# A change to a kernel

A Trainium2 kernel in raw Bass. Each change is traced through the code before it is run; then its result is given, and at the end why.

## The inputs

From the reference program:

~~~python
D_MODEL = 1024
BATCH = 1
SEQ = 256
DEPTH = 1
GRID_W = 64
CTX_LEN = 256
HEAD_DIM = 64
N_Q_HEADS = 8
N_KV_HEADS = 2
Q_PER_KV = N_Q_HEADS // N_KV_HEADS
ATTN_WIDTH = N_Q_HEADS * HEAD_DIM
KV_WIDTH = N_KV_HEADS * HEAD_DIM
WINDOW = 128
BLOCK = 128
ROPE_BASE = 10000.0
ROPE_PAIRS = HEAD_DIM // 4
CONV_WIDTH = D_MODEL // 2
CONV_K = 3
PEER_HEADS = 8
PEER_KEY_DIM = 256
PEER_N_KEYS = 128
PEER_N_EXPERTS = PEER_N_KEYS * PEER_N_KEYS
PEER_TOPK = 16
PEER_CHUNK = 128
N_MOD = 6
EPS = 1e-6
NEG_INF = -1e30
PROJ_SIZES = (ATTN_WIDTH, KV_WIDTH, KV_WIDTH, CONV_WIDTH, CONV_WIDTH, CONV_WIDTH, D_MODEL, D_MODEL)
PROJ_WIDTH = sum(PROJ_SIZES)
PROJ_SPLITS = tuple(int(s) for s in np.cumsum(PROJ_SIZES)[:-1])
KV_START = ATTN_WIDTH
KV_END = ATTN_WIDTH + 2 * KV_WIDTH
DEPTH_2 = 2
N_HEADS = 16
N_KV_HEADS_2 = 4
ROT_DIM = HEAD_DIM // 4
ROPE_THETA = 500000.0
MOBA_BLOCK = 256
MOBA_TOPK = 3
MOBA_QCHUNK = 32
D_FF = 2816
CONV_W = 3
N_A = DEPTH_2 // 2
N_B = DEPTH_2 - N_A
def setup_inputs(seed=0):
    out = dict(first_inputs(seed))
    for name, value in second_inputs(seed + 1).items():
        if name != "x":
            out[name + "_2"] = value
    return out
def setup_inputs(seed=0):
    import zlib
    import numpy as np
    out = dict(_drawn_inputs(seed))
    spreads = {}
    factors = {'attn_sink': 8.0,
     'attn_norm_2': 8.0,
     'kv_norm_2': 8.0,
     'sinks_b_2': 61.225,
     'ffn_norm_2': 4.712,
     'conv_b_2': 8.0,
     'final_norm_2': 8.316}
    for name, (base, spread) in spreads.items():
        noise = np.random.default_rng([zlib.crc32(name.encode()), seed]).standard_normal(out[name].shape)
        drawn = base * np.exp(spread * noise) if base else spread * noise
        out[name] = jnp.asarray(drawn.astype(out[name].dtype))
    for name, factor in factors.items():
        out[name] = (out[name] * factor).astype(out[name].dtype)
    return out
~~~

## The kernel

This version passes the check below. Parts that the changes do not touch are left out, as marked.

~~~python
from contextlib import ExitStack
import numpy as np
import concourse.bass as bass
from concourse import mybir
F32 = mybir.dt.float32
F32R = mybir.dt.float32r
U32 = mybir.dt.uint32
I32 = mybir.dt.int32
ALU = mybir.AluOpType
ACT = mybir.ActivationFunctionType
AX = mybir.AxisListType
P = 128
T = 256
TB = T // P
D = 1024
KT = D // P
# ... lines 17 to 28 left out
DOT_TILES = list(range(2 * KT, 3 * KT)) + list(range(4 * KT, 5 * KT)) + list(range(3 * KT, 4 * KT)) + list(range(5 * KT, 6 * KT))
# ... lines 30 to 38 left out
FF_TILES = D_FF // P
FF_STEPS = FF_TILES // 2
CONV_W = 3
LAYERS = 2
SLOTS = 3
CHUNK = 2048
# ... lines 45 to 57 left out
C_MEAN = C_ONES + P
C_FREQ = C_MEAN + P
C_EPS = C_FREQ + 1
# ... lines 61 to 68 left out
C_END = C_MASK + 10 * P
ALIGN = 8
V_C = 0
V_BMOD = 16
# ... lines 73 to 76 left out
V_KVN = V_CONV1 + CONV_W * CONV_TILES
V_FINAL2 = V_KVN + KT
# ... lines 79 to 82 left out
V_END = V_CONVW + LAYERS * CONV_W * 2 * FF_TILES
# ... lines 84 to 88 left out
        quarter, half = HD // 4, HD // 2
# ... lines 90 to 117 left out
        self.eng, self.sem, self.n = eng, sem, 0
        self.before = 0
# ... lines 120 to 133 left out
def build(nc, a, out):
    ctx = ExitStack()
    with ctx:
        def sb(name, shape, dt=F32):
            return ctx.enter_context(nc.sbuf_tensor(name, shape, dt))
        def sem(name):
            return ctx.enter_context(nc.semaphore(name))
        const = sb("const", [P, C_END])
        vcol = sb("vcol", [P, V_END])
# ... lines 143 to 149 left out
        c_row = sb("c_row", [P, D])[:, :]
# ... lines 151 to 154 left out
        rcol = sb("rcol", [P, TB])[:, :]
# ... lines 156 to 158 left out
        (wlow,) = over(("wlow", [P, SLOTS, CHUNK], F32R))
        wring = sb("wring", [P, SLOTS, CHUNK])
        head_sc, hits = over(("head_sc", [P, TB, PEER_HEADS, 2 * N_KEYS], F32), ("hits", [P, 2, TOPK, TOPK], F32))
        whigh = sb("whigh", [P, SLOTS, CHUNK], F32R)
        g_high, g_low = over(("g_high", [P, FF_TILES, T], F32R), ("g_low", [P, FF_TILES, T], F32R))
# ... lines 164 to 168 left out
        xT = sb("xT", [P, KT, T])
        hT = sb("hT", [P, KT, T])
        cT = sb("cT", [P, KT, T])
        a_high, a_low = over(("a_high", [P, KT, T], F32R), ("a_low", [P, KT, T], F32R))
        tok_a = sb("tok_a", [P, TB, D])
        tok_b = sb("tok_b", [P, TB, D])
# ... lines 175 to 178 left out
        lowered = sb("lowered", [P, 2, TB, 8])
        expsum = sb("expsum", [P, 2, TB, 8])
        sinkexp = sb("sinkexp", [P, 2, TB, 8])
        inverse = sb("inverse", [P, TB, 8])
        tmp = sb("tmp", [P, 2, 2 * T])
        diag = sb("diag", [P, DIAGS, P])
        coef = sb("coef", [P, 4])
# ... lines 186 to 195 left out
        experts = sb("experts", [P, TB, CHOSEN], U32)
        share = sb("share", [P, TB, CHOSEN])
        dots = sb("dots", [P, TB, CHOSEN])
# ... lines 199 to 204 left out
        banks = ctx.enter_context(nc.psum_tensor("banks", [P, 8, 512], F32))
# ... lines 206 to 217 left out
        v2 = arena[:, 2 * KT * T:3 * KT * T].rearrange("p (b n) -> p b n", b=TB)
# ... lines 219 to 225 left out
        ring += [t[:, :, :].rearrange("p b d -> p (b d)") for t in (tok_a, tok_b)]
        keysT = cT[:, :, :].rearrange("p k t -> p (k t)").rearrange("p (h n) -> p h n", n=P)
        mod_sum = spare[:, 0:len(MODS_DVE) * 2 * WIDE].rearrange("p (n s w) -> p n s w", n=len(MODS_DVE), s=2)
        dot_tiles = [region(4, 56 * T), region(4, 60 * T), hT[:, 0:4, :], hT[:, 4:8, :]]
        dot_tiles = [t.rearrange("p k t -> p (k t)") for t in dot_tiles]
        z_high, z_low = c_high[:, 0:4, :], c_low[:, 0:4, :]
        o_high, o_low = c_high[:, 4:8, :], c_low[:, 4:8, :]
        mod_early = [arena[:, i * CHUNK:(i + 1) * CHUNK].rearrange("p (k n) -> p k n", k=KT) for i in range(MODS_EARLY)]
# ... lines 234 to 239 stand in the diff
        averaging = const[:, C_MEAN:C_MEAN + P]
        ident_in, const_in = sem("ident_in"), sem("const_in")
        vec_in, more_in = sem("vec_in"), sem("more_in")
        x_in, ctx_in, keys_in = sem("x_in"), sem("ctx_in"), sem("keys_in")
        landed = [sem(f"landed{s}") for s in range(SLOTS)]
        cond_ready = sem("cond_ready")
        norm_squares, norm_sums, norm_root = sem("norm_squares"), sem("norm_sums"), sem("norm_root")
        gain_ready, ratio_ready = sem("gain_ready"), sem("ratio_ready")
        scale_ready, x_scaled = sem("scale_ready"), sem("x_scaled")
# ... lines 249 to 262 left out
        w_rounded, w_split = sem("w_rounded"), sem("w_split")
# ... lines 264 to 268 left out
        final_ready = sem("final_ready")
# ... lines 270 to 276 left out
        x_part = sem("x_part")
# ... lines 278 to 286 left out
        acc_ready, acc_turned, acc_read = sem("acc_ready"), sem("acc_turned"), sem("acc_read")
        proj2_made, proj2_read = sem("proj2_made"), sem("proj2_read")
        rot2_made, roped2 = sem("rot2_made"), sem("roped2")
        dup2_made, dup2_read = sem("dup2_made"), sem("dup2_read")
        wo_made, wo_read = sem("wo_made"), sem("wo_read")
        gate_made, value_made = sem("gate_made"), sem("value_made")
        gate_begun, value_begun = sem("gate_begun"), sem("value_begun")
# ... lines 294 to 300 stand in the diff
        group_count = [0]
        quad_count = [0, 0]
        finish_count = [0]
        TURN, WEIGH, BACK = 2, 4, 6
        FIRST_SLOT = 10
        def attention_plan(which):
            heads, each = ((HEADS_1, 2), (HEADS_2, 4), (HEADS_2, 4))[which]
# ... lines 308 to 310 left out
            for half in range(heads // 8):
                for qb in range(TB):
# ... lines 313 to 323 left out
            if which == 0:
                plan.update(q=q1, k=lambda h: kdup1[:, h // 4, :], v=v1, vcol=lambda h: (h // 4) * HD, o=o1)
            elif which == 1:
                plan.update(q=q2, k=lambda h: k2[:, h // 2, :], v=v2, vcol=lambda h: h * HD, o=o2)
            else:
                plan.update(q=q2, k=lambda h: kdup2[:, h // 4, :], v=v2, vcol=lambda h: (h // 4) * HD, o=o2)
# ... lines 330 to 346 left out
            else:
                plan["at"] = {FIRST_SLOT + 2 * n: g for n, g in enumerate(groups)}
                plan["slots"] = max(plan["at"]) + BACK + 2
                for slot in range(plan["slots"]):
# ... lines 351 to 398 left out
        for l in range(LAYERS):
# ... lines 400 to 406 left out
            wo_chunks.append([add(chunk_of((a["w_o_a_2"], a["w_o_b_2"])[l], i), (wo_made, 4 * l + i + 1))
                              for i in range(4)])
            first = splits
            up0 = l * 2 * FF_STEPS
            gate = add(chunk_of(a["w_up_2"], up0), (gate_made, l * FF_STEPS + 1))
            value = add(chunk_of(a["w_up_2"], up0 + FF_STEPS), (value_made, l * FF_STEPS + 1))
            slots = [gate["slot"], value["slot"], len_of_ring[0] % SLOTS]
            ffn_plan.append(dict(slots=slots, fills=[fills[slots[0]] - 1, fills[slots[1]] - 1, fills[slots[2]]],
                                 split=first))
            len_of_ring[0] += 2
            fills[slots[0]] += FF_STEPS
            fills[slots[1]] += FF_STEPS - 1
            fills[slots[2]] += FF_STEPS - 1
            splits += 3 * FF_STEPS - 2
# ... lines 421 to 427 left out
        def ffn_split(l, kind, i, last=False):
            base = 2 * ffn_plan[l]["split"]
            if kind == "down":
                return base + 4 + 6 * i + (0 if last else 4)
            return base + (0 if kind == "gate" else 2) + (6 * i - 2 if not isinstance(i, int) or i > 0 else 0)
        block = ctx.enter_context(nc.Block())
        @block.sync
        def _(sp):
            held = [None] * SLOTS
            def load(slot, src, used):
                if held[slot] is not None:
                    sp.wait_ge(*held[slot])
                sp.dma_start(wring[:, slot, :], src).then_inc(landed[slot], 16)
                held[slot] = used
            def load_mod(i):
                sp.dma_start(mod_early[i].rearrange("p k n -> p (k n)"), chunk_of(a["w_mod"], i)).then_inc(mod_in[i], 16)
            for i in range(3):
                load_mod(i)
            sp.dma_start(xT[:, :, :].rearrange("p k t -> p (k t)"), a["x"]).then_inc(x_in, 16)
            load_mod(3)
            sp.dma_start(c_row, a["c_rows"]).then_inc(c_row_in, 16)
            for i in range(4, MODS_EARLY):
                load_mod(i)
            sp.dma_start(cT[:, :, :].rearrange("p k t -> p (k t)"), a["ctx"]).then_inc(ctx_in, 16)
# ... lines 452 to 455 left out
            sp.dma_start(const[:, C_EARLY:], a["const"][:, C_EARLY:]).then_inc(const_in, 16)
            for l in range(LAYERS + 1):
                while at < len(chunks):
                    c = chunks[at]
                    if c is in_chunks[5]:
                        sp.wait_ge(h_ready, normed(1))
                        sp.dma_start(cT[:, :, :].rearrange("p k t -> p (k t)"), a["peer_sub_keys"]).then_inc(keys_in, 16)
                    if c is proj2_chunks[0][0]:
                        sp.wait_ge(row_in[(ROWS - 1) % RING], 16 * ((ROWS - 1) // RING + 1))
                    load(c["slot"], c["src"], c["used"])
                    at += 1
                    if l < LAYERS and c["used"][0] is value_made:
                        break
                if l == LAYERS:
                    break
                f0, slots = l * FF_STEPS, ffn_plan[l]["slots"]
                def ffn_up(i):
                    for s, made in ((0, gate_made), (1, value_made)):
                        cols = a["w_up_2"][bass.ds(i * P + (2 * l + s) * FF_STEPS * P, P), :]
                        load(slots[s], cols, (made, i + (f0 + 1)))
                def ffn_down(i, slot=slots[2]):
                    rows = a["w_down_2"][bass.ds(i * P + l * FF_STEPS * P, P), :]
                    load(slot, rows, (down_made, i + (f0 + 1)))
                ffn_up(1)
                ffn_down(0)
                with sp.Fori(2, FF_STEPS) as i:
                    held[slots[0]], held[slots[1]] = (gate_made, i + f0), (value_made, i + f0)
                    held[slots[2]] = (down_made, i + (f0 - 1))
                    ffn_up(i)
                    ffn_down(i - 1)
                held[slots[0]], held[slots[1]] = (gate_made, f0 + FF_STEPS), (value_made, f0 + FF_STEPS)
# ... lines 487 to 493 stand in the diff
        def _(pe):
            high_low = ((a_high, a_low), (c_high, c_low), (f_high, f_low))
            def passes(dst, w, x, k, first, last, w_moves=False):
                (wh, wl), (xh, xl) = w, x
                for n, (l, r) in enumerate(((wh, xh), (wh, xl), (wl, xh))):
                    if w_moves:
                        l, r = r, l
                    mm = nc.tensor.matmul(dst, l(k), r(k), start=first and n == 0, stop=last and n == 2)
                return mm
            def tile_pair(bank, c, operand, coming=None, only=(0, 1), columns=0):
                for j in only:
                    if columns % 2 == 0:
                        half = j if c["kts"] == KT else columns // 2
                        if j == 0 or c["kts"] == KT:
                            pe.wait_ge(w_split, 2 * c["split"] + half + 1)
                    at = (columns + j) * P
                    wh, wl = (t[:, c["slot"], :].rearrange("p (k n) -> p k n", k=c["kts"])[:, :, at:at + P]
                              for t in (whigh, wlow))
                    for k in range(c["kts"]):
                        if coming is not None and j == only[0] and k % 2 == 0:
                            pe.wait_ge(coming[0], coming[1] + k // 2 + 1)
                        mm = passes(banks[:, bank, j * T:(j + 1) * T],
                                    (lambda k: wh[:, k, :], lambda k: wl[:, k, :]),
# ... lines 517 to 528 left out
            def token_major(dst, c, operand, tb, lo, width):
                for k in range(KT):
                    mm = passes(dst, tuple((lambda k, t=t: t[:, c["slot"], :].rearrange("p (k n) -> p k n", k=KT)
                                            [:, k, lo:lo + width]) for t in (whigh, wlow)),
                                tuple((lambda k, t=t: t[:, k, tb * P:(tb + 1) * P]) for t in operand),
# ... lines 534 to 536 left out
            norms = 0
            def norm_sum(src=hT):
                nonlocal norms
                for k in range(KT):
                    if k % 2 == 0:
                        pe.wait_ge(norm_squares, (norms * KT + k) // 2 + 1)
                    mm = nc.tensor.matmul(norm_bank(norms), averaging, src[:, k, :], start=(k == 0),
                                          stop=(k == KT - 1))
                mm.then_inc(norm_sums, 1)
                norms += 1
            def scale_columns(which):
                pe.wait_ge(scale_ready, which + 1)
                for b in range(TB):
# ... lines 550 to 552 left out
            def mod_turn(p):
                pe.wait_ge(mod_row_read, p + 1)
                for j in range(2):
                    t = 2 * MODS_PE[p] + j
                    mm = nc.tensor.transpose(banks[:, 7, 2 * t:2 * t + 2], mod_row[:, p % 2, j * P:(j + 1) * P],
                                             ident[0:2, 0:2])
# ... lines 559 to 586 left out
            pe.wait_ge(norm_squares, KT)
            norm_sum(ctx_squares)
            def key_value(j, half):
                c = in_chunks[0]
                wh, wl = (t[:, c["slot"], :].rearrange("p (k n) -> p k n", k=KT)[:, :, half * P:(half + 1) * P]
                          for t in (whigh, wlow))
                pe.wait_ge(w_split, 2 * c["split"] + half + 1)
# ... lines 594 to 641 left out
                        mm = nc.tensor.matmul(banks[:, g["bank"], (h % 8) * HD:(h % 8 + 1) * HD],
                                              probsT[:, e % 4, b * P:(b + 1) * P],
                                              plan["v"][:, kb, plan["vcol"](h):plan["vcol"](h) + HD],
                                              start=(kb == 0), stop=(kb == blocks - 1))
# ... lines 646 to 653 left out
            def attention(which):
                plan = plans[which]
                groups = plan["groups"]
                def wo_part(g, half):
# ... lines 658 to 660 left out
                    for j in range(2):
                        pe.wait_ge(w_split, 2 * c["split"] + j + 1)
# ... lines 663 to 684 left out
                for g in range(4):
                    if g == 3:
                        wo_part(3, 0)
                    wo_part(g, 1).then_inc(wo_made, 1)
# ... lines 689 to 763 left out
            def turn_h2(g):
                if g >= 2:
                    pe.wait_ge(h2_read, g - 1)
                for j in range(4):
                    kt = 4 * (g % 2) + j
# ... lines 769 to 785 left out
            def turn_back(b):
# ... lines 787 to 789 left out
                for g in range(2):
                    for j in range(4):
                        kt = 4 * g + j
                        mm = nc.tensor.transpose(banks[:, g, j * P:(j + 1) * P], peer_acc[:, b, kt * P:(kt + 1) * P],
                                                 ident)
                    mm.then_inc(acc_turned, 1)
            for n in range(ROWS):
                b, k = divmod(n, CHOSEN)
                pe.wait_ge(diag_ready, n + 1)
                for half in range(2):
                    mm = nc.tensor.matmul(banks[:, 2 + 2 * b + half, :], diag[:, n % DIAGS, :],
                                          ring[n % RING][:, D + half * 512:D + (half + 1) * 512],
# ... lines 802 to 815 left out
            for l in range(LAYERS):
                pending = []
                def rotate():
# ... lines 819 to 825 left out
                    nc.tensor.matmul(banks[:, 3 + r % 2, :], const[:, C_ROT2:C_ROT2 + P], raw[:, r % 2, :],
                                     start=True, stop=True).then_inc(rot2_made, 1)
                    r += 1
                for (kind, c), chunk in zip(proj2[l], proj2_chunks[l]):
# ... lines 830 to 837 left out
                    if kind == "v":
                        pe.wait_ge(w_split, 2 * chunk["split"] + 2)
                        if c == 0:
                            scale_columns(l)
                        for b in range(TB):
# ... lines 843 to 846 left out
                    if norm is not None and norm != 5:
                        norm_sum()
                        if l == 0:
                            norm_sum(cT)
# ... lines 851 to 855 left out
                if l == 1:
                    pe.wait_ge(roped2, 9)
                    pe.wait_ge(rcol_read, 2)
                    for kv in range(KV_HEADS_2):
                        nc.tensor.matmul(banks[:, 6 + kv // 2, (kv % 2) * T:(kv % 2 + 1) * T],
                                         const[:, C_DUP + (kv % 2) * P:C_DUP + (kv % 2 + 1) * P], k2[:, kv // 2, :],
# ... lines 862 to 866 left out
                slots, f0 = ffn_plan[l]["slots"], l * FF_STEPS
                def ffn_up(i, first=False):
                    for s, made, taken in ((0, gate_made, gate_taken), (1, value_made, value_taken)):
                        if not (first and l == 0):
                            pe.wait_ge(taken, i + f0)
                        for j in range(2):
                            pe.wait_ge(w_split, ffn_split(l, ("gate", "value")[s], i) + (j + 1))
                            wh, wl = (t[:, slots[s], :].rearrange("p (k n) -> p k n", k=KT)[:, :, j * P:(j + 1) * P]
                                      for t in (whigh, wlow))
                            for k in range(KT):
                                if first and s == 0 and j == 0 and k % 2 == 0:
                                    pe.wait_ge(h_ready, normed((3, 6)[l], k + 2))
                                mm = passes(banks[:, 4 + s, j * T:(j + 1) * T],
                                            (lambda k: wh[:, k, :], lambda k: wl[:, k, :]),
                                            (lambda k: f_high[:, k, :], lambda k: f_low[:, k, :]), k, k == 0,
                                            k == KT - 1)
# ... lines 883 to 895 stand in the diff
                                                      w[:, t * P:(t + 1) * P], g,
# ... lines 897 to 925 stand in the diff
            act.dma_start(const[:, 0:C_EARLY], a["const"][:, 0:C_EARLY]).then_inc(ident_in, 16)
            act.dma_start(vcol[:, P:], a["vectors"][:, P:V_END]).then_inc(more_in, 16)
            act.dma_start(sinks, a["vectors"][:, V_END:]).then_inc(more_in, 16)
            act.dma_start(posi, a["positions_2"]).then_inc(more_in, 16)
            def copy(dst, src):
                return nc.scalar.activation(dst, src, ACT.Copy)
            def flat(v):
                return v.rearrange("p k t -> p (k t)")
            def round_weights(slot, kts, landed_value):
# ... lines 935 to 937 left out
                for src, dst in zip(half_views(slot, kts, wring), half_views(slot, kts, whigh)):
# ... lines 939 to 944 left out
            norms = 0
            def square(src, ready, count, step=1, dst=hT):
                nonlocal norms
                if norms >= 1:
                    act.wait_ge(norm_sums, norms)
                for g in range(4):
                    act.wait_ge(ready, count + (g + 1) * step)
                    nc.scalar.activation(dst[:, 2 * g:2 * g + 2, :], src[:, 2 * g:2 * g + 2, :],
                                         ACT.Square).then_inc(norm_squares, 1)
                norms += 1
            def sqrt(norm):
                act.wait_ge(norm_sums, norm + 1)
                nc.scalar.activation(root[:, norm % 2, :], norm_bank(norm), ACT.Sqrt,
                                     bias=const[:, C_EPS:C_EPS + 1]).then_inc(norm_root, 1)
            def square_x(norm):
                square(xT, x_part, 0)
                sqrt(norm)
            def round_gained(part, gain, high):
                for g in range(4):
                    act.wait_ge(x_part, part + g + 1)
                    for k in (2 * g, 2 * g + 1):
                        ins = nc.scalar.activation(high[:, k, :], xT[:, k, :], ACT.Copy, scale=gain[:, k:k + 1])
                    ins.then_inc(h_rounded, 1)
            def columns_out(which):
                act.wait_ge(rcol_made, which + 1)
                copy(rcol, banks[:, 7, 0:TB]).then_inc(rcol_read, 1)
# ... lines 971 to 976 left out
            nc.scalar.activation(csil[:, :, :].rearrange("p k s -> p s k"),
                                 vcol[:, V_C:V_C + 16].rearrange("p (s k) -> p s k", s=2), ACT.Silu).then_inc(cond_ready, 1)
            for p in range(ROWS_1):
                if p == 1:
                    square(xT, x_in, 16, step=0)
# ... lines 982 to 986 left out
                if p == 5:
                    act.wait_ge(mod_rows, 1)
                    square(cT, ctx_in, 16, step=0, dst=ctx_squares)
                rows_out(p)
            round_next()
            def shift(dst, count, group, which, high=None):
                for k in range(KT):
                    act.wait_ge(scaled, count + k + 1)
                    ins = nc.scalar.activation(dst[:, k, :], dst[:, k, :], ACT.Identity,
                                               bias=mod[:, group * KT + k, which:which + 1])
# ... lines 997 to 1004 left out
            shift(hT, 0, 0, 0, a_high)
            round_next()
            sqrt(1)
            shift(cT, KT, 0, 1, c_high)
# ... lines 1009 to 1014 left out
            def exps(g):
                width = g["blocks"] * P
                act.wait_ge(max_ready, g["n"] + 1)
                for j, h in enumerate(g["heads"]):
                    part = scores[:, g["n"] % 2, j * width:(j + 1) * width]
                    nc.scalar.activation(part, part, ACT.Exp, bias=lowered[:, g["half"], g["qb"], h % 8:h % 8 + 1],
                                         accum_out=expsum[:, g["half"], g["qb"], h % 8:h % 8 + 1]
# ... lines 1022 to 1105 left out
            def scores_out(h):
                act.wait_ge(ps_made, h + 1)
                copy(head_sc[:, :, h, :], banks[:, 4 + h % 2, :].rearrange("p (b n) -> p b n", b=TB)).then_inc(ps_read, 1)
# ... lines 1109 to 1127 left out
            def spread(n):
# ... lines 1129 to 1135 left out
                nc.scalar.activation(c, dot, ACT.Copy, scale=share[:, b, k:k + 1]).then_inc(coef_ready, 1)
# ... lines 1137 to 1139 left out
                nc.scalar.activation(diag[:, n % DIAGS, :], ident, ACT.Copy, scale=c).then_inc(diag_ready, 1)
# ... lines 1141 to 1162 left out
            for l in range(LAYERS):
                if l == 0:
# ... lines 1165 to 1168 left out
                    square(xT, x_part, 4)
                    norms += 1
                    for g in range(4):
                        for k in (2 * g, 2 * g + 1):
                            ins = nc.scalar.activation(cT[:, k, :], xT[:, k, :], ACT.Square,
                                                       scale=vcol[:, V_FINAL1 + k:V_FINAL1 + k + 1])
                        ins.then_inc(norm_squares, 1)
# ... lines 1176 to 1178 left out
                    nc.scalar.activation(root[:, 0, :], root[:, 0, :], ACT.Sqrt,
                                         bias=const[:, C_EPS:C_EPS + 1]).then_inc(norm_root, 1)
                else:
                    round_gained(12, vcol[:, V_KVN:V_KVN + KT], f_high)
                    square(xT, x_part, 12)
                    round_gained(12, vcol[:, V_ATTN + KT:V_ATTN + 2 * KT], a_high)
                    sqrt(6)
                    round_next()
                for n, (kind, c) in enumerate(proj2[l]):
# ... lines 1188 to 1191 left out
                    if kind == "v":
                        for b in range(TB):
                            ins = nc.scalar.activation(v2[:, b, c * WIDE:(c + 1) * WIDE],
                                                       banks[:, m % 3, b * WIDE:(b + 1) * WIDE], ACT.Copy,
                                                       scale=rcol[:, b:b + 1])
# ... lines 1197 to 1211 left out
                round_gained(8 + 8 * l, vcol[:, V_FFN + l * KT:V_FFN + (l + 1) * KT], f_high)
                square(xT, x_part, 8 + 8 * l)
                sqrt(5 + 2 * l)
                f0, fill, slots = l * FF_STEPS, ffn_plan[l]["fills"], ffn_plan[l]["slots"]
                bias0 = V_CONVB + l * 2 * FF_TILES
                tap0 = V_CONVW + (l * CONV_W + 2) * 2 * FF_TILES
                def begin(i, s, first):
                    taken, begun = ((gate_taken, gate_begun), (value_taken, value_begun))[s]
                    if not first:
                        act.wait_ge(ff_ready, i + f0)
                        act.sem_inc(act_pass, 1)
                    act.wait_ge(taken, i + (f0 + 1))
                    act.sem_inc(act_pass, 1)
                    for j in range(2):
                        t = i * 2 + (s * FF_TILES + j)
                        ins = nc.scalar.activation(cbuf[:, s, j, :], ubuf[:, s, j, :], ACT.Identity, bias=vcol[:, bass.ds(t + bias0, 1)],
                                                   scale=vcol[:, bass.ds(t + tap0, 1)])
                    ins.then_inc(begun, 1)
                def ffn(i, first=False, last=False):
                    begin(i, 0, first)
                    if not last:
                        round_weights(slots[0], KT, (i + (fill[0] + 2)) * 16)
                    begin(i, 1, first)
                    act.wait_ge(gate_done, i + (f0 + 1))
                    nc.scalar.activation(silu, tmp[:, 0, :], ACT.Silu).then_inc(silu_ready, 1)
                    if not last:
                        round_weights(slots[1], KT, (i + (fill[1] + 2)) * 16)
                    act.wait_ge(g_made, i + (f0 + 1))
                    act.sem_inc(act_pass, 1)
                    copy(g_high[:, bass.ds(i * 2, 2), :], cbuf[:, 1, :, :]).then_inc(g_rounded, 1)
                    if last:
                        round_weights(slots[0], 2, (fill[0] + FF_STEPS + 1) * 16)
                    else:
                        round_weights(slots[2], 2, (i + (fill[2] + 1)) * 16)
                ffn(0, first=(l == 0))
                with act.Fori(1, FF_STEPS - 1) as i:
                    ffn(i)
# ... lines 1249 to 1262 stand in the diff
                if n == 0:
                    pool.wait_ge(mod_rows, ROWS_1)
                if n == 2:
                    pool.wait_ge(h_ready, normed(1, 0))
                if n >= 4:
                    pool.wait_ge(tile_used, n - 3)
                pool.dma_start(dot_tiles[n % 4], a["w_mod_t"][(tile - 2 * KT) * P:(tile - 2 * KT + 1) * P, :]
                               ).then_inc(tile_in[n % 4], 16)
            for n in range(ROWS):
                b, k = divmod(n, CHOSEN)
                if n % TOPK == 0:
                    pool.wait_ge(chosen, n // TOPK + 1)
                if n >= RING:
                    pool.wait_ge(row_used, n - RING + 1)
                nc.gpsimd.indirect_dma_start(
# ... lines 1278 to 1283 stand in the diff
            def flat(v):
                return v.rearrange("p k t -> p (k t)")
            V = nc.vector
            def angles():
                ang, turns = tmp[:, 0, 0:T], tmp[:, 1, 0:T]
                dve.wait_ge(const_in, 16)
                dve.wait_ge(more_in, 48)
                step.link(V.tensor_scalar(sinks, sinks, -1.0, None, ALU.mult))
                step.link(V.tensor_copy(turns, posi))
                step.link(V.tensor_scalar(ang, turns, const[:, C_FREQ:C_FREQ + 1], None, ALU.mult))
                step.link(V.tensor_scalar(turns, ang, float(1 / (2 * np.pi)), None, ALU.mult))
# ... lines 1295 to 1301 left out
                V.tensor_scalar(tmp[:, 0, T:2 * T], turns, -1.0, float(np.pi / 2), ALU.mult, ALU.add).then_inc(angles_ready, 1)
            split_next = iter(to_split)
            def low_weights(slot, kts, count):
                for j, (w, high, low) in enumerate(zip(*(half_views(slot, kts, t) for t in (wring, whigh, wlow)))):
                    dve.wait_ge(w_rounded, count + (j + 1))
                    V.tensor_tensor(low, w, high.bitcast(F32), ALU.subtract).then_inc(w_split, 1)
# ... lines 1308 to 1313 left out
            def norm_inverse(i):
                dve.wait_ge(norm_root, i + 1)
                step.link(V.reciprocal(rstd[:, i % 2, :], root[:, i % 2, :]))
            def scale(dst, src, i, gain, ready, pairs=None, norm=None):
                def low(g):
                    dve.wait_ge(h_rounded, normed(norm, 2 * g + 2))
                    sl = slice(2 * g, 2 * g + 2)
# ... lines 1321 to 1328 left out
            def low_gained(norm, gain, high, low):
                for g in range(4):
                    dve.wait_ge(h_rounded, normed(norm, 2 * g + 2))
                    for k in (2 * g, 2 * g + 1):
                        ins = V.scalar_tensor_tensor(out=low[:, k, :], in0=xT[:, k, :], scalar=gain[:, k:k + 1],
                                                     in1=high[:, k, :].bitcast(F32), op0=ALU.mult, op1=ALU.subtract)
                    ins.then_inc(h_ready, 1)
            def modulation(first, last):
                bias = vcol[:, V_BMOD + first:V_BMOD + last].unsqueeze(2).to_broadcast([P, last - first, 2])
                return V.tensor_tensor(mod[:, first:last, :],
                                       banks[:, 7, 2 * first:2 * last].rearrange("p (t s) -> p t s", s=2), bias, ALU.add)
            def gains(n, group, which, norm):
                return V.scalar_tensor_tensor(out=gain1[:, n, :], in0=mod[:, group * KT:(group + 1) * KT, which],
                                              scalar=1.0, in1=vcol[:, norm:norm + KT], op0=ALU.add, op1=ALU.mult)
# ... lines 1343 to 1374 left out
            scale(hT, xT, 0, gain1[:, 0, :], scaled, (a_high, a_low), 0)
            low_next()
            norm_inverse(1)
            scale(cT, cT, 1, gain1[:, 1, :], scaled, (c_high, c_low), 1)
# ... lines 1379 to 1383 left out
            def dot_tile():
# ... lines 1385 to 1387 left out
                V.tensor_tensor_reduce(out=w, in0=w, in1=c_row, scale=1.0, scalar=0.0, op0=ALU.mult, op1=ALU.add,
                                       accum_out=mod[:, DOT_TILES[n], 0:1]).then_inc(tile_used, 1)
# ... lines 1390 to 1454 left out
                    V.tensor_tensor(sinkexp[:, g["half"], g["qb"], :], lowered[:, g["half"], g["qb"], :],
                                    sinks[:, g["sink0"]:g["sink0"] + 8], ALU.subtract).then_inc(sink_shifted, 1)
# ... lines 1457 to 1549 left out
                        V.tensor_tensor(sinkexp[:, g["half"], g["qb"], :], lowered[:, g["half"], g["qb"], :],
                                        sinks[:, g["sink0"]:g["sink0"] + 8], ALU.subtract).then_inc(sink_shifted, 1)
# ... lines 1552 to 1609 left out
            for g in range(4):
# ... lines 1611 to 1616 left out
                ins.then_inc(x_part, 1)
# ... lines 1618 to 1623 left out
            dve.wait_ge(x_part, 4)
# ... lines 1625 to 1721 left out
            def dot_product(n):
                b, k = divmod(n, CHOSEN)
                dve.wait_ge(row_in[n % RING], 16 * (n // RING + 1))
                V.tensor_tensor_reduce(out=ring[n % RING][:, 0:D], in0=ring[n % RING][:, 0:D], in1=h2tok[:, b, :],
                                       scale=1.0, scalar=0.0, op0=ALU.mult, op1=ALU.add,
                                       accum_out=dots[:, b, k:k + 1]).then_inc(dot_ready, 1)
            def turned_in(b):
                for g in range(2):
                    dve.wait_ge(acc_turned, 2 * b + g + 1)
                    for j in range(4):
# ... lines 1732 to 1736 left out
                        if b == TB - 1 and j % 2:
                            ins.then_inc(x_part, 1)
# ... lines 1739 to 1770 left out
            def both_norms():
                norm_inverse(3)
                step.link(V.tensor_tensor(turn[:, 0, :], rstd[:, 1, :], rstd[:, 1, :], ALU.mult))
                dve.wait_ge(norm_sums, 5)
# ... lines 1775 to 1778 left out
                dve.sem_inc(scale_ready, 1)
            def x_out():
                dve.wait_ge(norm_squares, 20)
                for k in range(KT):
                    ins = V.scalar_tensor_tensor(out=xT[:, k, :], in0=xT[:, k, :],
                                                 scalar=vcol[:, V_FINAL1 + k:V_FINAL1 + k + 1], in1=rstd[:, 1, :],
# ... lines 1785 to 1789 left out
            for l in range(LAYERS):
# ... lines 1791 to 1793 left out
                else:
                    low_gained(4, vcol[:, V_KVN:V_KVN + KT], f_high, f_low)
                    low_gained(5, vcol[:, V_ATTN + KT:V_ATTN + 2 * KT], a_high, a_low)
                    low_next()
                    norm_inverse(6)
                    dve.sem_inc(scale_ready, 1)
# ... lines 1800 to 1819 left out
                for g in range(4):
                    dve.wait_ge(wo_made, 4 * l + g + 1)
                    ins = V.tensor_tensor(flat(xT[:, 2 * g:2 * g + 2, :]), banks[:, g, :],
                                          flat(xT[:, 2 * g:2 * g + 2, :]), ALU.add)
                    ins.then_inc(x_part, 1)
                    if g < 3:
                        low_next()
                low_gained((3, 6)[l], vcol[:, V_FFN + l * KT:V_FFN + (l + 1) * KT], f_high, f_low)
                norm_inverse(5 + 2 * l)
                over_tiles = rstd[:, 1, :].unsqueeze(1).to_broadcast([P, 2, T])
                f0, slots = l * FF_STEPS, ffn_plan[l]["slots"]
                STEP = 4
                def take(i, s):
                    made, taken = ((gate_made, gate_taken), (value_made, value_taken))[s]
                    dve.wait_ge(made, i + (f0 + 1))
                    V.tensor_tensor(ubuf[:, s, :, :], banks[:, 4 + s, :].rearrange("p (j t) -> p j t", j=2), over_tiles,
                                    ALU.mult).then_inc(taken, 1)
                def taps(i, s, count):
                    begun, done = ((gate_begun, gate_done), (value_begun, value_done))[s]
                    dve.wait_ge(begun, i + (f0 + 1))
                    for back in (1, 2):
                        tap0 = V_CONVW + (l * CONV_W + 2 - back) * 2 * FF_TILES + s * FF_TILES
                        for j in range(2):
                            ins = V.scalar_tensor_tensor(
                                out=cbuf[:, s, j, back:T], in0=ubuf[:, s, j, 0:T - back],
                                scalar=vcol[:, bass.ds(i * 2 + (tap0 + j), 1)], in1=cbuf[:, s, j, back:T],
# ... lines 1846 to 1851 left out
                def ffn(i, last=False):
# ... lines 1853 to 1855 left out
                    if not last:
                        low_weights(slots[0], KT, ffn_split(l, "gate", i + 1))
                    take(i, 1)
                    taps(i, 1, count)
                    dve.wait_ge(value_done, i + (f0 + 1))
                    dve.wait_ge(silu_ready, i + (f0 + 1))
                    value = cbuf[:, 1, :, :].rearrange("p j t -> p (j t)")
                    V.tensor_tensor(value, value, silu, ALU.mult).then_inc(g_made, 1)
                    if not last:
                        low_weights(slots[1], KT, ffn_split(l, "value", i + 1))
                    dve.wait_ge(g_rounded, i + (f0 + 1))
                    low_pair(g_low[:, bass.ds(i * 2, 2), :], cbuf[:, 1, :, :],
                             g_high[:, bass.ds(i * 2, 2), :]).then_inc(ff_ready, 1)
                    low_weights(slots[0 if last else 2], 2, ffn_split(l, "down", i, last))
                ffn(0)
                with dve.Fori(1, FF_STEPS - 1) as i:
                    ffn(i)
# ... lines 1873 to 1890 stand in the diff
             v["conv_w_2"]]
    rows, at = [], 0
    for part, end in zip(order, [8, V_BMOD, V_N1, V_N2, V_FINAL1, V_CONV1, V_KVN, V_FINAL2, V_FINAL2 + KT, V_ATTN, V_FFN,
                                 V_CONVB, V_CONVB + LAYERS * 2 * FF_TILES, V_CONVW, V_END]):
        rows.append(np.zeros((end - at, P), np.float32) if part is None else part.reshape(end - at, P))
        at = end
    sinks = np.concatenate([v["attn_sink"][0], v["sinks_b_2"][0]])
    return np.ascontiguousarray(np.concatenate([np.concatenate(rows).T, np.tile(sinks, (P, 1))], axis=1))
def feature_major(x):
    return np.ascontiguousarray(x.reshape(T, KT, P).transpose(2, 1, 0)).reshape(P, KT * T)
# ... lines 1901 to 1904 left out
def column_chunks(w, width):
    w = w.reshape(-1, w.shape[-2] // P, P, w.shape[-1] // width, width)
    return np.ascontiguousarray(w.transpose(0, 3, 2, 1, 4)).reshape(-1, CHUNK)
def row_chunks(w):
    w = w.reshape(-1, 2, P, D)
    return np.ascontiguousarray(w.transpose(0, 2, 1, 3)).reshape(-1, CHUNK)
def kernel(**inputs):
    import concourse.bacc as bacc
    from concourse.bass_utils import run_bass_kernel_spmd as run
    nc = bacc.Bacc("TRN2", target_bir_lowering=False, num_devices=1)
# ... lines 1915 to 1920 stand in the diff
    arrays["peer_sub_keys"] = np.ascontiguousarray(
        inputs["peer_sub_keys"][0].reshape(2 * PEER_HEADS, N_KEYS, P).transpose(2, 0, 1)).reshape(P, 2 * PEER_HEADS * N_KEYS)
    arrays["positions_2"] = np.ascontiguousarray(np.tile(inputs["positions_2"], (P, 1)))
    for name, width in COLUMN_CHUNKS.items():
        arrays[name] = column_chunks(arrays[name], width)
    arrays["w_down_2"] = row_chunks(arrays["w_down_2"])
    arrays["peer_uv"] = np.concatenate([inputs["peer_u"][0], inputs["peer_v"][0]], axis=1)
    aps, feed = {}, {}
    for name, v in arrays.items():
        feed[f"in_{name}"] = v
        aps[name] = nc.dram_tensor(f"in_{name}", v.shape, mybir.dt.from_np(v.dtype), kind="ExternalInput").ap()
    out = nc.dram_tensor("out_x", (1, T, D), F32, kind="ExternalOutput").ap()
# ... lines 1933 to 1935 left out
~~~

## The check

Each version is built for the chip and then run in the instruction-level simulator with its race detector on. The run must end, and the outputs must be finite and agree with the reference within bounds. A version can fail by a data race, a semaphore race, a deadlock, NaN or inf, wrong values, a read of memory that it has not written, or a refusal by the build. The simulator fills memory that was never written with NaN and refuses most reads of bytes that still belong to an earlier tile.

## Change 1, to the kernel above

~~~diff
--- before.py
+++ after.py
@@ -234,6 +234,7 @@
         ctx_squares = region(KT, 0)
         kv_turned = arena[:, 32 * T:34 * T]
         h2tok = scores
+        final_rows, row_squares = tok_b[:, 0, :], tok_b[:, 1, :]
         peer_acc = hT[:, :, :].rearrange("p (b k) t -> p b (k t)", b=TB)
         ident = const[:, C_IDENT:C_IDENT + P]
         ones = const[:, C_ONES:C_ONES + P]
@@ -294,7 +295,11 @@
         gate_done, value_done = sem("gate_done"), sem("value_done")
         silu_ready, ff_ready = sem("silu_ready"), sem("ff_ready")
         down_made = sem("down_made")
-        out_turned, out_read, out_stored = sem("out_turned"), sem("out_read"), sem("out_stored")
+        final_rows_in, x_rows_made = sem("final_rows_in"), sem("x_rows_made")
+        rows_squared, rows_gained = sem("rows_squared"), sem("rows_gained")
+        row_mean = sem("row_mean")
+        row_root, row_inverse = sem("row_root"), sem("row_inverse")
+        out_half, out_stored = sem("out_half"), sem("out_stored")
         dve_step, act_pass = sem("dve_step"), sem("act_pass")
         def mask(first, blocks):
             return const[:, C_MASK + first * P:C_MASK + (first + blocks) * P]
@@ -487,7 +492,7 @@
                 held[slots[2]] = (down_made, f0 + FF_STEPS - 1)
                 ffn_down(FF_STEPS - 1, slots[0])
             for b in range(TB):
-                sp.wait_ge(out_read, 2 * (b + 1))
+                sp.wait_ge(out_half, 2 * (b + 1))
                 sp.dma_start(out[0, b * P:(b + 1) * P, :], tok_a[:, b, :]).then_inc(out_stored, 16)
             sp.wait_ge(out_stored, 16 * TB)
         @block.tensor
@@ -883,13 +888,16 @@
                         mm.then_inc(made, 1)
                         if first and s == 0:
                             norm_sum()
+                def down_pair(i, kk, last):
+                    pe.wait_ge(w_split, ffn_split(l, "down", i, last) + (kk + 1))
+                    weights = (t[:, slots[0 if last else 2], :].rearrange("p (k n) -> p k n", k=2)[:, kk, :]
+                               for t in (whigh, wlow))
+                    return tuple(weights), tuple(t[:, bass.ds(i * 2 + kk, 1), :].rearrange("p a t -> p (a t)")
+                                                 for t in (g_high, g_low))
                 def ffn_down(i, first=False, last=False):
                     pe.wait_ge(ff_ready, i + (f0 + 1))
                     for kk in range(2):
-                        pe.wait_ge(w_split, ffn_split(l, "down", i, last) + (kk + 1))
-                        wh, wl = (t[:, slots[0 if last else 2], :].rearrange("p (k n) -> p k n", k=2)[:, kk, :]
-                                  for t in (whigh, wlow))
-                        gh, gl = (t[:, bass.ds(i * 2 + kk, 1), :].rearrange("p a t -> p (a t)") for t in (g_high, g_low))
+                        (wh, wl), (gh, gl) = down_pair(i, kk, last)
                         for t in range(KT):
                             for n, (w, g) in enumerate(((wh, gh), (wh, gl), (wl, gh))):
                                 mm = nc.tensor.matmul(banks[:, t // 2, (t % 2) * T:(t % 2 + 1) * T],
@@ -897,29 +905,47 @@
                                                       start=(first and t % 2 == 0 and kk == 0 and n == 0),
                                                       stop=(last and kk == 1 and n == 2), skip_group_check=True)
                     mm.then_inc(down_made, 1)
+                def x_by_rows():
+                    for b in range(TB):
+                        for k in range(KT):
+                            nc.tensor.matmul(banks[:, 2 * b + k // 4, (k % 4) * P:(k % 4 + 1) * P],
+                                             xT[:, k, b * P:(b + 1) * P], ident, start=(k % 4 == 0), stop=False,
+                                             skip_group_check=True)
+                def down_rows(i, b, kk, last):
+                    (wh, wl), (gh, gl) = down_pair(i, kk, last)
+                    for g, w in ((gh, wh), (gh, wl), (gl, wh)):
+                        for half in range(2):
+                            mm = nc.tensor.matmul(banks[:, 2 * b + half, :], g[:, b * P:(b + 1) * P],
+                                                  w[:, half * 512:(half + 1) * 512], start=False,
+                                                  stop=(last and kk == 1), skip_group_check=True)
+                    return mm
+                def ffn_down_rows(i, last=False):
+                    pe.wait_ge(ff_ready, i + (f0 + 1))
+                    if last:
+                        for b in range(TB):
+                            for kk in range(2):
+                                mm = down_rows(i, b, kk, last)
+                            mm.then_inc(x_rows_made, 1)
+                        return
+                    for kk in range(2):
+                        for b in range(TB):
+                            mm = down_rows(i, b, kk, last)
+                    mm.then_inc(down_made, 1)
                 ffn_up(0, True)
                 ffn_up(1)
-                ffn_down(0, True)
-                with pe.Fori(2, FF_STEPS) as i:
-                    ffn_up(i)
-                    ffn_down(i - 1)
-                ffn_down(FF_STEPS - 1, False, True)
-            def turn_out(g):
-                for j in range(4):
-                    kt = 4 * (g % 2) + j
-                    pe.wait_ge(final_ready, kt + 1)
-                    mm = nc.tensor.transpose(banks[:, g, j * P:(j + 1) * P], cT[:, kt, (g // 2) * P:(g // 2 + 1) * P],
-                                             ident)
-                mm.then_inc(out_turned, 1)
-            turn_out(0)
-            pe.wait_ge(norm_squares, 4 * (norms + 1))
-            for b in range(TB):
-                for k in range(KT):
-                    mm = nc.tensor.matmul(banks[:, 7, b:b + 1], hT[:, k, b * P:(b + 1) * P], averaging[:, 0:1],
-                                          start=(k == 0), stop=(k == KT - 1))
-            mm.then_inc(norm_sums, 1)
-            for g in range(1, 4):
-                turn_out(g)
+                if l == LAYERS - 1:
+                    x_by_rows()
+                    ffn_down_rows(0)
+                    for i in range(2, FF_STEPS):
+                        ffn_up(i)
+                        ffn_down_rows(i - 1)
+                    ffn_down_rows(FF_STEPS - 1, True)
+                else:
+                    ffn_down(0, True)
+                    with pe.Fori(2, FF_STEPS) as i:
+                        ffn_up(i)
+                        ffn_down(i - 1)
+                    ffn_down(FF_STEPS - 1, False, True)
         @block.scalar
         def _(act):
             act.dma_start(vcol[:, 0:P], a["vectors"][:, 0:P]).then_inc(vec_in, 16)
@@ -1249,14 +1275,23 @@
                 ffn(FF_STEPS - 1, last=True)
                 for _ in range(2):
                     round_next()
-            square(xT, x_part, 20)
-            act.wait_ge(norm_sums, 9)
-            nc.scalar.activation(rcol, banks[:, 7, 0:TB], ACT.Sqrt, bias=const[:, C_EPS:C_EPS + 1]).then_inc(norm_root, 1)
-            act.wait_ge(scale_ready, 3)
-            for g in range(4):
-                act.wait_ge(out_turned, g + 1)
-                nc.scalar.activation(tok_a[:, g // 2, (g % 2) * 512:(g % 2 + 1) * 512], banks[:, g, :], ACT.Copy,
-                                     scale=rcol[:, g // 2:g // 2 + 1]).then_inc(out_read, 1)
+            for b in range(TB):
+                act.wait_ge(x_rows_made, b + 1)
+                for half in range(2):
+                    if half == 1:
+                        act.wait_ge(rows_gained, 2 * b + 1)
+                    nc.scalar.activation(row_squares[:, half * 512:(half + 1) * 512], banks[:, 2 * b + half, :], ACT.Square,
+                                         accum_out=coef[:, 2 * b + half:2 * b + half + 1]).then_inc(rows_squared, 1)
+                act.wait_ge(rows_squared, 2 * b + 2)
+                nc.scalar.activation(coef[:, 2 * b:2 * b + 1], coef[:, 2 * b:2 * b + 1], ACT.Identity,
+                                     bias=const[:, C_EPS:C_EPS + 1], scale=1.0 / D).then_inc(row_mean, 1)
+                act.wait_ge(row_mean, b + 1)
+                nc.scalar.activation(rcol[:, b:b + 1], coef[:, 2 * b + 1:2 * b + 2], ACT.Sqrt,
+                                     bias=coef[:, 2 * b:2 * b + 1], scale=1.0 / D).then_inc(row_root, 1)
+                act.wait_ge(row_inverse, b + 1)
+                act.wait_ge(rows_gained, 2 * b + 2)
+                nc.scalar.activation(tok_a[:, b, 512:D], tok_a[:, b, 512:D], ACT.Copy,
+                                     scale=rcol[:, b:b + 1]).then_inc(out_half, 1)
         @block.gpsimd
         def _(pool):
             for n, tile in enumerate(DOT_TILES):
@@ -1278,6 +1313,8 @@
                     out=ring[n % RING], out_offset=None, in_=a["peer_uv"],
                     in_offset=bass.IndirectOffsetOnAxis(ap=experts[:, b, k:k + 1], axis=0),
                 ).then_inc(row_in[n % RING], 16)
+            pool.wait_ge(wo_made, 4 * LAYERS)
+            pool.dma_start(final_rows, a["final_rows"]).then_inc(final_rows_in, 16)
         @block.vector
         def _(dve):
             step = Steps(dve, dve_step)
@@ -1873,18 +1910,29 @@
                 ffn(FF_STEPS - 1, last=True)
                 step.n += STEP * FF_STEPS
                 low_next()
+                if l == LAYERS - 1:
+                    break
                 dve.wait_ge(down_made, (l + 1) * FF_STEPS)
                 for g in range(4):
                     ins = V.tensor_tensor(flat(xT[:, 2 * g:2 * g + 2, :]), banks[:, g, :],
                                           flat(xT[:, 2 * g:2 * g + 2, :]), ALU.add)
                     ins.then_inc(x_part, 1)
                 low_next()
-            for k in range(KT):
-                dve.wait_ge(x_part, 20 + k // 2 + 1)
-                V.tensor_scalar(cT[:, k, :], xT[:, k, :], vcol[:, V_FINAL2 + k:V_FINAL2 + k + 1], None, ALU.mult
-                                ).then_inc(final_ready, 1)
-            dve.wait_ge(norm_root, 9)
-            V.reciprocal(rcol, rcol).then_inc(scale_ready, 1)
+            dve.wait_ge(final_rows_in, 16)
+            for b in range(TB):
+                dve.wait_ge(x_rows_made, b + 1)
+                for half in (1, 0):
+                    if half == 0:
+                        dve.wait_ge(rows_squared, 2 * b + 1)
+                    cols = slice(half * 512, (half + 1) * 512)
+                    V.tensor_tensor(tok_a[:, b, cols], banks[:, 2 * b + half, :], final_rows[:, cols],
+                                    ALU.mult).then_inc(rows_gained, 1)
+                dve.wait_ge(row_root, b + 1)
+                V.reciprocal(rcol[:, b:b + 1], rcol[:, b:b + 1]).then_inc(row_inverse, 1)
+                dve.wait_ge(rows_gained, 2 * b + 2)
+                dve.wait_ge(row_inverse, b + 1)
+                V.tensor_scalar(tok_a[:, b, 0:512], tok_a[:, b, 0:512], rcol[:, b:b + 1], None, ALU.mult
+                                ).then_inc(out_half, 1)
 def vectors(v):
     order = [v["c"][0], v["c_ctx"], v["b_mod"][0], v["norm1_g"][0], v["norm2_g"][0], v["final_g"], v["conv_w"][0],
              v["kv_norm_2"], v["final_norm_2"], None, v["attn_norm_2"], v["ffn_norm_2"], v["conv_b_2"], None,
@@ -1915,6 +1963,7 @@
     arrays = {name: np.ascontiguousarray(inputs[name]) for name in NAMES}
     arrays["w_mod_t"] = np.ascontiguousarray(inputs["w_mod"][0][:, 2 * D:].T)
     arrays["c_rows"] = np.ascontiguousarray(np.tile(inputs["c"], (P, 1)))
+    arrays["final_rows"] = np.ascontiguousarray(np.tile(inputs["final_norm_2"].reshape(1, D), (P, 1)))
     arrays["const"] = shape_constants()
     arrays["vectors"] = vectors(inputs)
     arrays["x"], arrays["ctx"] = feature_major(inputs["x"][0]), feature_major(inputs["ctx"][0])
~~~

### Trace

1. Hunks in order.
- Names: `final_rows, row_squares` are `tok_b[:, 0, :]` and `tok_b[:, 1, :]`.
- Semaphores: `out_turned`, `out_read` go; eight new ones come, among them `out_half`.
- sync: the store waits on `out_half` at 2*(b+1).
- tensor: `down_pair` is factored out; `x_by_rows`, `down_rows`, `ffn_down_rows` write banks 0 to 3 token-major for the last layer, in a Python loop; the final transposes and norm sums go.
- scalar: squares with `accum_out=coef`, mean, root, half of the scaling.
- gpsimd: loads `final_rows` after `wo_made` 8.
- vector: a `break` in the last layer, then gain, reciprocal and half of the scaling.
- host: `arrays["final_rows"]`, [128, 1024].

2. `x_by_rows` shapes. `matmul(dst, xT[:, k, b*P:(b+1)*P], ident)` gives lhsT.T @ I: 128 tokens by the 128 features of tile k, in bank 2b + k//4, columns (k%4)*128. For b=0 k=0 bank 0 columns 0:128; k=3 bank 0 columns 384:512; k=4 bank 1; b=1 k=7 bank 3 columns 384:512. `start=(k % 4 == 0)` clears the bank's bits once. The Trainium skill's PSUM page says a write without the flag overwrites where the bit is clear, so k=1 to 3 overwrite and leave all 512 bits set. No later start touches banks 0 to 3, so `down_rows` adds onto x.

3. Is `xT` final, and are banks 0 to 3 free, when `x_by_rows` runs? It has no wait. Before it, `ffn_up(0, True)` waits on `h_ready` for `normed((3, 6)[l], k + 2)` up to k=6. DVE increments that in `low_gained`, after its four adds that read banks 0 to 3 into `xT`. `ffn_up(1)` then waits `taken` at 1 + f0, so `take(0, 0)` has run, which needs `norm_inverse(7)` and thus ACT's `sqrt(7)`. The norm bank was therefore read as well, wherever it lies. Later writers of `xT`: the add after `down_made` sits behind the `break`, so none in layer 1.

4. `down_rows` shapes. g is [128 ff, 256]; the slice of 128 tokens is stationary. w is [128 ff, 1024] from `"p (k n) -> p k n"` with k=2; the 512-column half is moving, so the output is exactly one bank. The operands stay F32R on both sides as before, and the products are the same three. Loop: i=0 once, i=1 to 9 through `range(2, 11)`, i=10 last with `slots[0]`. `down_pair` with `i=10, last=True` gives the old base + 4 + 60 split value. `ffn_split` on integers above 0 takes the same `6 * i - 2` branch as the register form.

5. In the last call `stop` is true for kk=1 on all three products, not only the third. Does a later product restart the bank? `start=False` remains, and the PSUM page says the last flag behaves as zero; `skip_group_check=True` covers the group check. The sum continues.

6. `down_made` in layer 1 reaches 11 + 10 = 21, since the last call increments `x_rows_made` instead. Who waits for 22? DVE's `dve.wait_ge(down_made, (l + 1) * FF_STEPS)` is skipped by the `break`. sync's largest used wait is i + (f0 - 1) at i=10, value 20; the value 21 held for `slots[2]` is never used, because the last load goes to `slots[0]`, held by `gate_made`. No hang there. The dropped second `low_next()` could only split a weight chunk beyond layer 1's value chunk; the printed plan adds none after it.

7. `final_rows`: what else owns `tok_b`? It is a ring slot for expert rows, and the declaration `a_high, a_low = over(...)` just before `tok_a` suggests shared bytes. The body of `over` is left out. Under sharing, the last PE readers of `a_low` are the `wo_part` matmuls of layer 1's attention, and the last of these raises the eighth `wo_made` on the in-order PE. Ring reads by DVE and PE are earlier still. `pool.wait_ge(wo_made, 4 * LAYERS)` equals 8, DVE's own highest `4 * l + g + 1`. `ubuf`, `cbuf` and `silu` are defined in lines left out; whether any lies in `tok_b` cannot be checked, so nothing is charged to it.

8. Bank sharing between ACT and DVE at the end. For b=0 after `x_rows_made` 1: ACT squares bank 0 while DVE multiplies bank 1. ACT's second square waits `rows_gained` 1, the end of DVE's bank 1 read; DVE's second waits `rows_squared` 1, the end of ACT's bank 0 read. PE is writing banks 2 and 3 then. For b=1 the values are 3 and 3, banks 2 and 3. No two engines share a bank. Each multiply has one PSUM input and one SBUF input, which is legal.

9. Arithmetic. `coef` has 4 columns, 2b + half fills 0 to 3. After `rows_squared` 2b+2, Identity makes s0/D + eps in column 2b; after `row_mean` b+1, Sqrt makes sqrt(s1/D + s0/D + eps) in `rcol[:, b]`. The bias is a [128,1] operand. Stale `coef` from the expert phase: the scalar tables page describes the accumulator as summing the instruction's results, and `expsum` is reused the same way across attentions. Reciprocal waits `row_root`; ACT scales columns 512:1024 after `row_inverse` and `rows_gained` 2b+2; DVE scales 0:512 after both of its own. Each same-engine read of a fresh result has its wait.

10. WAW on `row_squares`: b=1 rewrites columns 0:512 after `rows_squared` 2 was waited for. Closed by that wait.

11. `out_half` has two incrementing engines. Can the wait for 2 be met by DVE's b=0 and b=1 without ACT's b=0? DVE's second increment needs `row_inverse` 2, hence `row_root` 2, an ACT instruction after ACT's b=0 `Copy`. ACT is strict FIFO per the Trainium skill's TensorE page. Conversely ACT's b=1 increment needs `row_inverse` 2, issued by DVE after its b=0 increment. So the first two increments are always b=0's.

12. Host: `final_norm_2` reshaped to (1, 1024) and tiled to [128, 1024] matches the DMA; the name enters `arrays` before the loop that makes `aps`. Eight semaphores come and two named ones go in the hunk, plus `out_stored` kept. `final_ready` merely goes unused.

13. Weighing: no printed line gives a fault. The riskiest accesses are the DMA into `tok_b` during the FFN, closed by `pool.wait_ge(wo_made, 4 * LAYERS)` as far as the printed uses go, and the two-engine `out_half`, closed by the `row_root`/`row_inverse` chain. The forecast is a pass, with the unseen placement of FFN buffers as the main doubt.

Verdict before the run: it passes the check (chance of passing: 82 in 100).

### Result

The version passed the check.

## Why change 1 passed

A near version failed with a data race:

~~~text
PsumBankConflict: PSUM bank conflict (core 0): Activation READ(banks) and the earlier DVE READ(banks) both use PSUM bank 0, partitions 0-31, and nothing orders them: the earlier instruction is DVE instruction #2027 and engine Activation is only synchronized with DVE instructions through #2026.
Prior Instruction I-13888 : DVE TensorTensor wait:S[x_rows_made]>=1 out=[dt.float32@tok_a_set:[[2048, 128], [1, 1024]]] in=[dt.float32@banks_set:[[4096, 128], [1, 1024]], dt.float32@tok_b_set:[[2048, 128], [1, 1024]]] op=AluOpType.mult  update:S[rows_gained]++1
[cut]
~~~

From that version to this one (the hunks that bear on the fault; one other is left out):

~~~diff
--- before.py
+++ after.py
@@ -1277,11 +1278,17 @@
             for b in range(TB):
                 act.wait_ge(x_rows_made, b + 1)
-                nc.scalar.activation(row_squares, banks[:, 2 * b:2 * b + 2, :].rearrange("p h n -> p (h n)"), ACT.Square,
-                                     accum_out=rcol[:, b:b + 1]).then_inc(rows_squared, 1)
-                act.wait_ge(rows_squared, b + 1)
-                nc.scalar.activation(rcol[:, b:b + 1], rcol[:, b:b + 1], ACT.Sqrt, bias=const[:, C_EPS:C_EPS + 1],
-                                     scale=1.0 / D).then_inc(row_root, 1)
+                for half in range(2):
+                    if half == 1:
+                        act.wait_ge(rows_gained, 2 * b + 1)
+                    nc.scalar.activation(row_squares[:, half * 512:(half + 1) * 512], banks[:, 2 * b + half, :], ACT.Square,
+                                         accum_out=coef[:, 2 * b + half:2 * b + half + 1]).then_inc(rows_squared, 1)
+                act.wait_ge(rows_squared, 2 * b + 2)
+                nc.scalar.activation(coef[:, 2 * b:2 * b + 1], coef[:, 2 * b:2 * b + 1], ACT.Identity,
+                                     bias=const[:, C_EPS:C_EPS + 1], scale=1.0 / D).then_inc(row_mean, 1)
+                act.wait_ge(row_mean, b + 1)
+                nc.scalar.activation(rcol[:, b:b + 1], coef[:, 2 * b + 1:2 * b + 2], ACT.Sqrt,
+                                     bias=coef[:, 2 * b:2 * b + 1], scale=1.0 / D).then_inc(row_root, 1)
                 act.wait_ge(row_inverse, b + 1)
-                act.wait_ge(rows_gained, b + 1)
+                act.wait_ge(rows_gained, 2 * b + 2)
                 nc.scalar.activation(tok_a[:, b, 512:D], tok_a[:, b, 512:D], ACT.Copy,
                                      scale=rcol[:, b:b + 1]).then_inc(out_half, 1)
@@ -1915,9 +1922,13 @@
             for b in range(TB):
                 dve.wait_ge(x_rows_made, b + 1)
-                V.tensor_tensor(tok_a[:, b, :], banks[:, 2 * b:2 * b + 2, :].rearrange("p h n -> p (h n)"), final_rows,
-                                ALU.mult).then_inc(rows_gained, 1)
+                for half in (1, 0):
+                    if half == 0:
+                        dve.wait_ge(rows_squared, 2 * b + 1)
+                    cols = slice(half * 512, (half + 1) * 512)
+                    V.tensor_tensor(tok_a[:, b, cols], banks[:, 2 * b + half, :], final_rows[:, cols],
+                                    ALU.mult).then_inc(rows_gained, 1)
                 dve.wait_ge(row_root, b + 1)
                 V.reciprocal(rcol[:, b:b + 1], rcol[:, b:b + 1]).then_inc(row_inverse, 1)
-                dve.wait_ge(rows_gained, b + 1)
+                dve.wait_ge(rows_gained, 2 * b + 2)
                 dve.wait_ge(row_inverse, b + 1)
                 V.tensor_scalar(tok_a[:, b, 0:512], tok_a[:, b, 0:512], rcol[:, b:b + 1], None, ALU.mult
~~~

The easiest place to break is the end, where ACT and DVE both read the token sums in banks 0 to 3 and both are released by the same `x_rows_made`. The deciding rule comes from the message and from the Trainium skill's PSUM page: two engines may not use one bank and quadrant together, reads against reads included.

The near version read both banks of a block at once on each engine: ACT's `Square` over `banks[:, 2 * b:2 * b + 2, :]` and DVE's `V.tensor_tensor(tok_a[:, b, :], ...)` over the same view. DVE instruction #2027, I-13888, waits only for `S[x_rows_made]>=1`. The Activation READ, whose line is cut, is synchronized only through #2026; that `Square` is the only read of `banks` in ACT's printed closing loop, so bank 0 conflicts.

This version splits by bank and runs the halves in opposite order, `for half in (1, 0)` on DVE against 0, 1 on ACT. `act.wait_ge(rows_gained, 2 * b + 1)` holds ACT off bank 2b+1 until DVE has read it. `dve.wait_ge(rows_squared, 2 * b + 1)` holds DVE off bank 2b until ACT has. The values are 1 for b=0 and 3 for b=1. The split sum of squares is joined by `row_mean` and the `Sqrt` bias.

The trace in hindsight. The forecast was right. Step 8 decided it: it names the two crossing waits, and its values 1 and 3 recount correctly. Recounted: `down_made` ends at 11 + 10 = 21 with 20 the largest wait used, the last split offset is 4 + 60, and `wo_made` reaches 8.

Step 13 ranks the `tok_b` load and `out_half` as riskiest, while the near run broke at step 8's banks.

Step 7 rested on the left-out `over` and on unseen buffer places; steps 3 and 6 also lean on left-out `normed` and `low_next`. The passing run settles step 7's doubt, step 9's stale `coef` and step 11's two incrementers for the simulator only; on a chip they are not run.

To carry over. When a change lets ScalarE and VectorE both read the same PSUM result after one producer semaphore, check bank by bank that a wait separates the two reads, since read against read also conflicts. Check too that the crossing waits name the first half each engine finishes.
